# A change to a kernel

A Trainium2 kernel in Tile for eight cores. Each change is traced through the code before it is run; then its result is given, and at the end why.

## The inputs

From the reference program:

~~~python
D_MODEL = 2048
BATCH = 1
SEQ = 256
DEPTH = 2
HEAD_V = 128
N_HEADS_TOTAL = D_MODEL // HEAD_V
DIFF_HEADS = N_HEADS_TOTAL // 2
GLA_HEADS = N_HEADS_TOTAL // 4
RET_HEADS = N_HEADS_TOTAL - DIFF_HEADS - GLA_HEADS
DIFF_QK = HEAD_V // 2
GLA_DK = HEAD_V // 2
GLA_DV = HEAD_V
GLA_GATE_RANK = 16
GLA_TAU = 16.0
GLA_CHUNK = 32
RET_DK = HEAD_V // 2
RET_DV = HEAD_V
RET_CHUNK = 64
ROPE_BASE = 10000.0
N_BUCKETS = 32
MAX_DISTANCE = 128
Q_BLOCK = 128
D_FF = ((8 * D_MODEL // 3 + 255) // 256) * 256
CONV_W = 3
EPS = 1e-6
DIFF_W = DIFF_HEADS * HEAD_V
GLA_W = GLA_HEADS * GLA_DV
RET_W = RET_HEADS * RET_DV
MIX_W = DIFF_W + GLA_W + RET_W
IN_SPLITS = (DIFF_HEADS * 2 * DIFF_QK, DIFF_HEADS * 2 * DIFF_QK, DIFF_W,
             GLA_HEADS * GLA_DK, GLA_HEADS * GLA_DK, GLA_W, GLA_W, GLA_GATE_RANK, GLA_GATE_RANK,
             RET_HEADS * RET_DK, RET_HEADS * RET_DK, RET_W, RET_W)
IN_W = sum(IN_SPLITS)
kernel_name = 'hybrid_parallel_head_encoder'
def setup_float32(seed: int = 0) -> dict:
    key = jax.random.key(0)
    ks = jax.random.split(key, 16)
    nrm = jax.random.normal
    base_logit = jnp.log(2.0 ** (5.0 + jnp.arange(RET_HEADS, dtype=F32)) - 1.0)
    return {
        'x': nrm(ks[0], (BATCH, SEQ, D_MODEL), F32),
        'ln1_g': 1.0 + 0.02 * nrm(ks[1], (DEPTH, D_MODEL), F32),
        'w_in': nrm(ks[2], (DEPTH, D_MODEL, IN_W), F32) * D_MODEL ** -0.5,
        'diff_lambda': 0.1 * nrm(ks[3], (DEPTH, 4, DIFF_QK), F32),
        'rel_bias': 0.5 * nrm(ks[4], (N_BUCKETS, DIFF_HEADS), F32),
        'gla_gate_w': nrm(ks[5], (DEPTH, 2, GLA_GATE_RANK, GLA_HEADS * GLA_DK), F32) * GLA_GATE_RANK ** -0.5,
        'gla_gate_b': 0.1 * nrm(ks[6], (DEPTH, 2, GLA_HEADS * GLA_DK), F32),
        'ret_decay_logit': base_logit + 0.05 * nrm(ks[7], (DEPTH, 2, RET_HEADS), F32),
        'head_gain': 1.0 + 0.02 * nrm(ks[8], (DEPTH, MIX_W), F32),
        'w_o': nrm(ks[9], (DEPTH, MIX_W, D_MODEL), F32) * MIX_W ** -0.5,
        'ln2_g': 1.0 + 0.02 * nrm(ks[10], (DEPTH, D_MODEL), F32),
        'w_up': nrm(ks[11], (DEPTH, D_MODEL, 2 * D_FF), F32) * D_MODEL ** -0.5,
        'conv_w': nrm(ks[12], (DEPTH, CONV_W, 2 * D_FF), F32) * CONV_W ** -0.5,
        'conv_b': 0.02 * nrm(ks[13], (DEPTH, 2 * D_FF), F32),
        'w_down': nrm(ks[14], (DEPTH, D_FF, D_MODEL), F32) * D_FF ** -0.5,
        'final_g': 1.0 + 0.02 * nrm(ks[15], (D_MODEL,), F32),
    }
def setup_float32(seed=0):
    import zlib
    import numpy as np
    out = dict(_drawn_inputs(seed))
    spreads = {}
    factors = {'gla_gate_b': 3.44, 'head_gain': 3.025, 'ln2_g': 2.965, 'conv_b': 2.854, 'final_g': 2.744}
    for name, (base, spread) in spreads.items():
        noise = np.random.default_rng([zlib.crc32(name.encode()), seed]).standard_normal(out[name].shape)
        drawn = base * np.exp(spread * noise) if base else spread * noise
        out[name] = __import__('jax').numpy.asarray(drawn.astype(out[name].dtype))
    for name, factor in factors.items():
        out[name] = (out[name] * factor).astype(out[name].dtype)
    return out
def setup_inputs():
    return {k: jnp.asarray(v).astype(jnp.bfloat16) for k, v in setup_float32(0).items()}
~~~

## The kernel

This version passes the check below. Parts that the changes do not touch are left out, as marked.

~~~python
import math
import numpy as np
import ml_dtypes
import concourse.bass as bass
from concourse import mybir
BF = mybir.dt.bfloat16
F32 = mybir.dt.float32
AF = mybir.ActivationFunctionType
OP = mybir.AluOpType
AX = mybir.AxisListType
GROUP = [list(range(8))]
D = 2048
T = 256
FF = 5632
FC = 704
EPS = 1e-6
NBF = ml_dtypes.bfloat16
LN_EXP_SET = "natural_log_exp_and_others"
def input_shard_spec():
    cores = ("core_a", "core_b", "hbm")
    return {
        "w_o": (None, None, cores),
        "w_down": (None, None, cores),
        "rel_bias": (None, cores),
        "final_g": (cores,),
    }
def _buckets():
    rel = np.arange(-(T - 1), T, dtype=np.int32)
    half, max_exact = 16, 8
    ret = np.where(rel > 0, half, 0)
    n = np.abs(rel)
    nf = np.maximum(n, 1).astype(np.float32)
    large = max_exact + (
        np.log(nf / np.float32(max_exact)) / np.float32(math.log(128 / max_exact)) * np.float32(half - max_exact)
    ).astype(np.int32)
    large = np.minimum(large, half - 1)
    return ret + np.where(n < max_exact, n, large)
def _constants():
    p = np.arange(128)
    ident = np.eye(128)
    flip = np.eye(128)[::-1]
    small = np.concatenate([ident, flip], 1)
    inv = 1.0 / (np.float32(10000.0) ** np.linspace(0.0, 1.0, 32, dtype=np.float32))
    ang = np.arange(T, dtype=np.float32)[None, :] * inv[:, None].astype(np.float32)
    cos = np.concatenate([np.cos(ang), np.cos(ang)], 0)
    sin = np.concatenate([np.sin(ang), -np.sin(ang)], 0)
# ... lines 47 to 66 left out
def kernel(tc, ins, outs):
    from contextlib import ExitStack
    with ExitStack() as es:
        _kernel(tc, ins, outs, es)
def _kernel(tc, ins, outs, es):
    nc = tc.nc
    V, A, PE, SP, G = nc.vector, nc.scalar, nc.tensor, nc.sync, nc.gpsimd
# ... lines 74 to 76 left out
    wk = es.enter_context(tc.sbuf_pool(name="wk", bufs=1))
    wk2 = es.enter_context(tc.sbuf_pool(name="wk2", bufs=2))
    ps = es.enter_context(tc.psum_pool(name="ps", bufs=8))
    def bank(name="bk"):
        return ps.tile([128, 512], F32, name=name, tag="b")
    def bank16(name="bk16"):
        return ps.tile([128, 1024], BF, name=name, tag="b")
    started = set()
    def mm(out, lhsT, rhs, bk, stop=True, pin=False, quad=None):
        key = (id(bk), quad)
        first = key not in started
        started.add(key)
        keep.append(bk)
        pin_(PE.matmul(out, lhsT=lhsT, rhs=rhs, start=first, stop=stop, skip_group_check=True))
    def pin_(i_):
        return tc.keep_in_program_order(i_)
# ... lines 93 to 101 left out
    xt = [gp.tile([128, D], BF, name=f"xt{t}", tag=f"hgt{3 + t}") for t in range(2)]
    SP.dma_start(out=xt[0][:], in_=x[0, 0:128, :])
    small = cst.tile([128, 256], BF, name="small")
    A.dma_start(out=small[:], in_=d_small[:, :])
    ident, flip = small[:, 0:128], small[:, 128:256]
    lnrows = cst.tile([64, 128], BF, name="lnrows")
    SP.dma_start(out=lnrows[0:32], in_=ins["ln1_g"].rearrange("l (k p) -> (l k) p", p=128))
    SP.dma_start(out=lnrows[32:64], in_=ins["ln2_g"].rearrange("l (k p) -> (l k) p", p=128))
    SP.dma_start(out=xt[1][:], in_=x[0, 128:256, :])
    rb_ = cst.tile([32, 1], BF, name="rb_")
    A.dma_start(out=rb_[:], in_=ins["rel_bias"][:, :])
    oh = cst.tile([32, 512], BF, name="oh")
    A.dma_start(out=oh[:], in_=d_oh[:, :])
# ... lines 115 to 119 left out
    cols = cst.tile([128, 8], F32, name="cols")
    kind = cst.tile([128, 2, 256], BF, name="kind")
    SP.dma_start(out=cols[:], in_=d_cols[bass.ds(kindr, 1)].rearrange("a p c -> p (a c)"))
    base = wk.tile([128, 128], F32, name="base", tag="md")
    G.iota(base[:], pattern=[[1, 128]], base=0, channel_multiplier=-1, allow_small_or_imprecise_dtypes=True)
    prow = cst.tile([1, 8, 64], BF, name="prow")
    G.dma_start(out=prow[:].rearrange("p a b -> p (a b)"), in_=ins["diff_lambda"][:, :, :].rearrange("a b c -> (a b c)").unsqueeze(0))
    dl = cst.tile([1, 4], BF, name="dl")
    G.dma_start(out=dl[:], in_=ins["ret_decay_logit"][:, :, :].rearrange("a b h -> (a b) h")[:, bass.ds(hr, 1)].rearrange("a h -> h a"))
    gw = []
    for l in range(2):
        g_ = cst.tile([32, 128], BF, name=f"gw{l}")
# ... lines 132 to 135 left out
    gb = cst.tile([2, 2, 64], BF, name="gb")
    G.dma_start(out=gb[:], in_=ins["gla_gate_b"][:, :, bass.ds(hr * 64, 64)])
    hg = cst.tile([4, 128], BF, name="hg")
    G.dma_start(out=hg[0:2], in_=ins["head_gain"][:, bass.ds(pid * 128, 128)])
    G.dma_start(out=hg[2:4], in_=ins["head_gain"][:, bass.ds(pid * 128 + 1024, 128)])
    lno = cst.tile([4, 2, 128], BF, name="lno")
    G.dma_start(out=lno[0:2], in_=ins["ln1_g"][:, bass.ds(pid * 256, 256)].rearrange("l (m p) -> l m p", m=2))
    G.dma_start(out=lno[2:4], in_=ins["ln2_g"][:, bass.ds(pid * 256, 256)].rearrange("l (m p) -> l m p", m=2))
    cwa = wp.tile([8, FC], BF, name="cwa", tag="w_dn0")
    cwg = wp.tile([8, FC], BF, name="cwg", tag="w_dn1")
# ... lines 146 to 149 left out
    cwh = cst.tile([8, 128], BF, name="cwh")
    chain = []
    gates = {}
    SYNC = lambda: mybir.DependencyInfo(mybir.DependencyClass.Sync, mybir.DependencyReason.DATA)
    def ldw(out, in_, depth=2, gate=None):
        i_ = SP.dma_start(out=out, in_=in_)
        if len(chain) >= depth:
            tc.add_manual_dep(i_.ins, chain[-depth].ins.name, SYNC(), reason="bounded weight queue")
        chain.append(i_)
        if gate is not None:
            gates.setdefault(gate, []).append(i_)
    def event(gate, ins):
        for d in gates.get(gate, []):
            tc.add_manual_dep(d.ins, ins.ins.name, SYNC(), reason="weights behind an exchange")
    def load_w_in(l):
        v = w_in[l].rearrange("(r m p) c -> m p r c", m=2, p=128)
        ga = wp.tile([128, 16, 32], BF, name="w_ga")
        qk = wp.tile([128, 16, 128], BF, name="w_qk")
        dqk = wp.tile([128, 16, 256], BF, name="w_dqk")
        vv = wp.tile([128, 16, 256], BF, name="w_vv")
        lr = wp.tile([128, 16, 128], BF, name="w_lr")
        def ld(*parts, gate=(), depth=3 if l == 0 else 2):
            for m in range(2):
                for dst, c0, off, n in parts:
                    src = v[m][:, :, off:off + n] if isinstance(off, int) else v[m][:, :, bass.ds(off, n)]
                    ldw(dst[:, 8 * m:8 * m + 8, c0:c0 + n], src, depth=depth, gate=gate[0] if gate else None)
                    gate = gate[1:]
        ld((ga, 0, 4608, 32), gate=(None, "h4") if l else (), depth=4)
        ld((qk, 0, lin, 64), (qk, 64, lin + 256, 64), gate=("h5",) if l else (), depth=4 if l else 3)
        if l == 0:
            SP.dma_start(out=kind[:].rearrange("p a b -> p (a b)"), in_=d_kind[bass.ds(kindr, 1)].rearrange("a p c -> p (a c)"))
        if l == 0:
            ld((dqk, 0, pid * 128, 128), (dqk, 128, pid * 128 + 1024, 128))
        else:
            for h, g_ in ((0, "dp"), (4, "d")):
                ldw(dqk[:, h:h + 4, 0:128], v[0][:, h:h + 4, bass.ds(pid * 128, 128)], depth=3, gate=g_)
            for m, e in ((0, 1), (1, 0), (1, 1)):
                ldw(dqk[:, 8 * m:8 * m + 8, 128 * e:128 * e + 128], v[m][:, :, bass.ds(pid * 128 + 1024 * e, 128)], depth=3)
        ld((vv, 128, lin2 + 512, 128), (vv, 0, pid * 128 + 2048, 128), depth=3)
        ld((lr, 0, lin2 + 1024, 128), depth=3)
        return ga, qk, dqk, vv, lr
    def load_w_o(l):
        v = ins["w_o"][l].rearrange("(k p) c -> p k c", p=128)
        out = []
        for h in range(2):
            t_ = wp.tile([128, 8, 256], BF, name=f"w_o{h}")
            ldw(t_[:], v[:, 8 * h:8 * h + 8, :])
            out.append(t_)
        return out
    def load_w_up(l):
        v = w_up[l].rearrange("(r m p) c -> m p r c", m=2, p=128)
        gate = {(0, 0, 0, 1): "ml0", (0, 0, 1, 0): "o0", (0, 0, 1, 1): "o0", (1, 0, 0, 1): "ml1", (1, 0, 1, 0): "o1", (1, 0, 1, 1): "o1"}
        out = []
        for h, (c0, n, hole) in enumerate(((0, 384, 0), (384, 320, 64))):
            ts = []
            for m in range(2):
                t_ = wp.tile([128, 8, 2 * n + hole], BF, name=f"w_up{h}{m}")
                for ag in range(2):
                    o = ag * (n + hole)
                    src = v[m][:, :, bass.ds(pid * FC + ag * FF + c0, n)]
                    if (h, m, ag) == (0, 0, 0):
                        ldw(t_[:, 0:6, o:o + n], src[:, 0:6])
                        ldw(t_[:, 6:8, o:o + n], src[:, 6:8], gate="md0" if l == 0 else "ml1")
                    elif (l, h, m, ag) == (1, 0, 0, 1):
                        ldw(t_[:, 0:6, o:o + n], src[:, 0:6], gate="ml1")
                        ldw(t_[:, 6:8, o:o + n], src[:, 6:8], gate="o1q")
                    else:
                        ldw(t_[:, :, o:o + n], src, gate=gate.get((l, h, m, ag)))
                ts.append(t_)
            out.append(ts)
        return out
    def load_w_down(l):
        v = ins["w_down"][l].rearrange("(r q) c -> q r c", r=8)
        out = []
        for i in range(5):
            t_ = wp.tile([128, 8, 256], BF, name=f"w_dn{i}")
            ldw(t_[:], v[128 * i:128 * i + 128])
            out.append(t_)
        hh = wp.tile([128, 4, 256], BF, name="w_dnh")
        for e in range(2):
            ldw(hh[64 * e:64 * e + 64], v[640:704].rearrange("q (r e) c -> e q r c", e=2)[e])
        out.append(hh)
        return out
    W = {}
    W[0] = [load_w_in(0)]
    xs = wk.tile([128, 2, 256], BF, name="xs", tag="pay")
    SP.dma_start(out=xs[:], in_=x[0].rearrange("(t p) d -> p t d", p=128)[:, :, bass.ds(pid * 256, 256)])
    fgb = cst.tile([128, 256], BF, name="fgb")
    SP.dma_start(out=fgb[:], in_=ins["final_g"][:].partition_broadcast(128))
    W[0] += [load_w_o(0), load_w_up(0)]
    ones2 = cst.tile([128, 256], BF, name="ones")
    V.memset(ones2[:], 1.0)
    ones = ones2[:, 0:128]
    ones32 = cst.tile([128, 128], F32, name="ones32")
    V.memset(ones32[:], 1.0)
    isret = cols[:, 5:6]
    epsc = cst.tile([128, 1], F32, name="epsc")
    V.memset(epsc[:], EPS)
    rels, msks = [], []
    for e in range(2):
        rl = cst.tile([128, 256], F32, name=f"rel{e}")
        sg_ = 1.0 if e == 0 else -1.0
        V.tensor_scalar(rl[:, 0:128], base[:], sg_, 0.0, op0=OP.mult, op1=OP.max)
        V.tensor_scalar(rl[:, 128:256], base[:], sg_, 128.0, op0=OP.mult, op1=OP.add)
        mk = cst.tile([128, 128], BF, name=f"msk{e}")
        V.tensor_scalar(mk[:], base[:], 0.0, None, op0=OP.is_ge if e == 0 else OP.is_le)
        rels.append(rl[:])
        msks.append(mk[:])
    id32 = cst.tile([128, 128], F32, name="id32")
    V.tensor_copy(id32[:], ident)
    selt = cst.tile([128, 4, 128], BF, name="selt")
    for e in range(2):
        idv = ident[:, 64 * e:64 * e + 64]
        V.tensor_copy(selt[:, 2 * e].rearrange("p (d c) -> p d c", d=2), idv.unsqueeze(1).to_broadcast([128, 2, 64]))
        sw = selt[:, 2 * e + 1].rearrange("p (d c) -> p d c", d=2)
        V.tensor_copy(sw[:, :, 0:32], idv[:, 32:64].unsqueeze(1).to_broadcast([128, 2, 32]))
        V.tensor_copy(sw[:, :, 32:64], idv[:, 0:32].unsqueeze(1).to_broadcast([128, 2, 32]))
    sel = [selt[:, i] for i in range(4)]
    ss0 = wk.tile([128, 2], F32, name="ss0")
    junk = gp.tile([128, D], BF, name="junk", tag="hgt2")
    for t in range(2):
        tc.keep_in_program_order(A.activation(junk[:], xt[t][:], AF.Square, accum_out=ss0[:, t:t + 1]))
    lng = cst.tile([128, 64], F32, name="lng")
    pb = bank16()
    pin_(PE.transpose(pb[:, 0:64], lnrows[:], ident[0:64, 0:64]))
    V.tensor_copy(lng[:], pb[:, 0:64])
    bk = bank()
    pin_(PE.matmul(bk[0:1, :], lhsT=rb_[:], rhs=oh[:], start=True, stop=True))
    br = wk.tile([1, 512], BF, name="br", tag="P")
    V.tensor_scalar(br[:], bk[0:1, :], 8.0, None, op0=OP.mult)
    scr = nc.dram_tensor("bias_scr", [1, 512], BF)
    hank = cst.tile([128, 2, 256], BF, name="hank")
    A.dma_start(out=scr[:, :], in_=br[:])
    for t in range(2):
        A.dma_start(out=hank[:, t], in_=bass.AP(scr, 128 - 128 * t, [[1, 128], [1, 256]]))
    def rstd_col(ss, n=2):
        ln_ = wk2.tile([128, n], F32, name=f"ln_{n}")
        A.activation(ln_[:], ss, AF.Ln, scale=1.0 / D, bias=epsc[:])
        rc = wk2.tile([128, n], F32, name=f"rc{n}")
        A.activation(rc[:], ln_[:], AF.Exp, scale=-0.5)
        return rc
    def rstd_bcast(rc):
        dg = wk.tile([128, 2, 128], F32, name="dg", tag="la_az")
        for t in range(2):
            V.tensor_scalar(dg[:, t], id32[:], rc[:, t:t + 1], None, op0=OP.mult)
        b = bank("rbk")
        pin_(PE.matmul(b[:, 0:256], lhsT=ones32[:], rhs=dg[:].rearrange("p t c -> p (t c)"), start=True, stop=True))
        rb = wk.tile([128, 256], F32, name="rb")
        A.copy(rb[:], b[:, 0:256])
        return rb
    xg0 = [gp.tile([128, 8, 256], BF, name=f"xin{m}", tag=f"xd{m}") for m in range(2)]
    P_ = {}
    rp = wk.tile([32, 4, 32], BF, name="rp")
    V.tensor_copy(rp[:], ident[0:32, 0:32].unsqueeze(1).to_broadcast([32, 4, 32]))
    def warm(n):
        t = bank("warm")
        for _ in range(n):
            pin_(PE.matmul(t[:, 0:256], lhsT=ones, rhs=ones2[:], start=True, stop=True))
    def prep_gate():
        tg = bank()
        for l in range(2):
            mm(tg[:, 128 * l:128 * l + 128], rp[:].rearrange("p a b -> p (a b)"), gw[l][:], tg)
        P_["gw"] = cst.tile([128, 2, 128], BF, name="gw4")
        V.tensor_copy(P_["gw"][:].rearrange("p a b -> p (a b)"), tg[:, 0:256])
    pbs = [bank16() for _ in range(4)]
    for t in range(2):
# ... lines 316 to 320 left out
    for kt in range(16):
        r, m = kt // 2, kt % 2
        src = pbs[kt // 4][:, 256 * (kt % 4):256 * (kt % 4) + 256]
        if kt < 6 or kt % 2 == 0:
            V.tensor_scalar(xg0[m][:, r], src, lng[:, kt:kt + 1], None, op0=OP.mult)
        else:
            A.activation(xg0[m][:, r], src, AF.Copy, scale=lng[:, kt:kt + 1])
    rc = rstd_col(ss0[:])
    def hn_sq(o_ps, tag):
        sq = wk.tile([128, 256], BF, name="sq_" + tag, tag=tag)
        A.activation(sq[:], o_ps, AF.Square)
        return sq
    def hn_sum(sq):
        b = bank("hn")
        pin_(PE.matmul(b[:, 0:256], lhsT=ones, rhs=sq[:], start=True, stop=True))
        return b
    def hn_rs(b, tag):
        ln_ = wk.tile([128, 256], F32, name="rs_" + tag, tag=tag)
        A.activation(ln_[:], b[:, 0:256], AF.Ln, scale=1.0 / 128, bias=epsc[:])
        A.activation(ln_[:], ln_[:], AF.Exp, scale=-0.5)
        return ln_
    def sigmoid_of(z, shape, tagp):
        zc = wk2.tile(shape, F32, name=f"{tagp[:2]}_zc")
        c_ = V.tensor_scalar(zc[:], z, -44.0, None, op0=OP.max)
        A.activation(zc[:], zc[:], AF.Exp, scale=-1.0)
        A.activation(zc[:], zc[:], AF.Ln, bias=1.0)
        sg = wk2.tile(shape, BF, name=f"{tagp[:2]}_sg")
        A.activation(sg[:], zc[:], AF.Exp, scale=-1.0)
        return sg
    def log_sigmoid(out, z, shape, tagp):
        az = wk.tile(shape, F32, name=f"{tagp}_az")
        V.tensor_scalar(az[:], z, -40.0, None, op0=OP.max)
        A.activation(az[:], az[:], AF.Exp, scale=-1.0)
        A.activation(az[:], az[:], AF.Ln, bias=1.0)
        V.scalar_tensor_tensor(out, in0=az[:], scalar=-1.0, in1=z, op0=OP.mult, op1=OP.min)
    def prep_head():
        t = bank16()
        pin_(PE.transpose(t[:, 0:4], hg[:], ident[0:4, 0:4]))
        hgc = P_["hgc"] = cst.tile([128, 4], F32, name="hgc")
        V.tensor_copy(hgc[:], t[:, 0:4])
        for l in range(2):
            lam_init = 0.8 - 0.6 * math.exp(-0.3 * l)
            V.tensor_scalar(hgc[:, l:l + 1], hgc[:, l:l + 1], 1.0 - lam_init, None, op0=OP.mult)
    def prep_row():
        lpr = wk.tile([1, 4, 64], F32, name="lpr", tag="z")
        pv = prow[:].rearrange("p (b e) c -> p b e c", e=2)
        V.tensor_tensor(lpr[:], pv[:, :, 0], pv[:, :, 1], op=OP.mult)
        lsum = wk.tile([1, 4], F32, name="lsum")
        V.tensor_reduce(lsum[:], lpr[:], axis=AX.X, op=OP.add)
        A.activation(lsum[:], lsum[:], AF.Exp)
        row = wk.tile([1, 8], F32, name="row")
        for l in range(2):
            lam_init = 0.8 - 0.6 * math.exp(-0.3 * l)
            V.scalar_tensor_tensor(row[:, l:l + 1], in0=lsum[:, 2 * l:2 * l + 1], scalar=lam_init, in1=lsum[:, 2 * l + 1:2 * l + 2], op0=OP.add, op1=OP.subtract)
        dlf = wk.tile([1, 4], F32, name="dlf")
        V.tensor_copy(dlf[:], dl[:])
        log_sigmoid(row[:, 2:6], dlf[:], [1, 4], "lg")
        t = bank()
        pin_(PE.matmul(t[:, 0:6], lhsT=ones32[0:1, :], rhs=row[:, 0:6], start=True, stop=True))
        lam = cst.tile([128, 2], F32, name="lam")
        V.tensor_copy(lam[:], t[:, 0:2])
        lg = cst.tile([128, 4], F32, name="lg")
        V.tensor_scalar(lg[:], t[:, 2:6], isret, None, op0=OP.mult)
        P_["lam"], P_["lg"] = lam, lg
    P_["dec"] = {}
    def prep_decay(l):
        lg = P_["lg"]
        dd = []
        for e in range(2):
            ex = wk.tile([128, 256], F32, name="dec_ex", tag="z")
            pin_(A.activation(ex[:], rels[e], AF.Exp, scale=lg[:, 2 * l + e:2 * l + e + 1]))
            d_ = cst.tile([128, 384], BF, name=f"dec{l}{e}")
            eng = G if l == 0 else V
# ... lines 394 to 396 left out
            dd.append(d_)
        P_["dec"][l] = dd
    def prep_conv():
        V.tensor_copy(cwh[:, 0:64], cwa[:, 640:704])
        V.tensor_copy(cwh[:, 64:128], cwg[:, 640:704])
        pb = bank16()
        for i in range(5):
            pin_(PE.transpose(pb[:, 16 * i:16 * i + 8], cwa[:, 128 * i:128 * i + 128], ident[0:8, 0:8]))
            pin_(PE.transpose(pb[:, 16 * i + 8:16 * i + 16], cwg[:, 128 * i:128 * i + 128], ident[0:8, 0:8]))
        pin_(PE.transpose(pb[:, 80:88], cwh[:], ident[0:8, 0:8]))
        cw = cst.tile([128, 12, 8], F32, name="cw")
        V.tensor_copy(cw[:, 0:11].rearrange("p a b -> p (a b)"), pb[:, 0:88])
        P_["cw"] = cw
    def prep_own():
        pb = P_["pb_own"] = bank16()
        for m in range(2):
            for t in range(2):
                pin_(PE.transpose(pb[:, 256 * m + 128 * t:256 * m + 128 * t + 128], xs[:, t, 128 * m:128 * m + 128], ident))
        for m in range(2):
            pin_(PE.transpose(pb[:, 512 + 4 * m:516 + 4 * m], lno[:, m], ident[0:4, 0:4]))
    def prep_own_out():
        pb = P_["pb_own"]
        xo = cst.tile([128, 2, 256], F32, name="xo")
        pin_(V.tensor_copy(xo[:].rearrange("p a b -> p (a b)"), pb[:, 0:512]))
        lnog = cst.tile([128, 2, 4], F32, name="lnog")
        V.tensor_copy(lnog[:].rearrange("p a b -> p (a b)"), pb[:, 512:520])
        P_["lnog"], P_["xo"] = lnog, xo
    def in_mix(l, xk, wts):
        ga_w, qk_w, dqk_w, vv_w, lr_w = wts
        b_ga, b_qk, b_d, b_k, b_v = bank("b_ga"), bank("b_qk"), bank("b_d"), bank("b_k"), bank("b_v")
        def go(out, wcol, bk, ms, rs=range(8)):
            for m in ms:
                for r in rs:
                    mm(out, wcol(8 * m + r), xk(m, r), bk, stop=(m, r) == (1, 7))
        def p_ga(ms):
            for m in ms:
                for r in range(8):
                    j = r % 4
                    mm(b_ga[32 * j:32 * j + 32, 0:256], ga_w[:, 8 * m + r], xk(m, r), b_ga, stop=m == 1 and r >= 4, quad=j)
        p_qk = lambda ms: go(b_qk[:, 0:256], lambda k: qk_w[:, k], b_qk, ms)
        p_dq = lambda ms: go(b_d[:, 0:256], lambda k: dqk_w[:, k, 0:128], b_d, ms)
        p_dk = lambda ms: go(b_k[:, 0:256], lambda k: dqk_w[:, k, 128:256], b_k, ms)
        p_lr = lambda ms, rs=range(8): go(b_qk[:, 256:512], lambda k: lr_w[:, k], b_qk, ms, rs)
        def p_v(t, ms=(0, 1)):
            for m in ms:
                for r in range(8):
                    mm(b_v[:, 256 * t:256 * t + 256], xk(m, r)[:, 128 * t:128 * t + 128], vv_w[:, 8 * m + r], b_v, stop=(m, r) == (1, 7))
        R = {}
        def e_ga():
            ga = wk.tile([128, 256], BF, name="ga")
            V.tensor_tensor(ga[:], b_ga[:, 0:256], rb[:], op=OP.mult)
            R["ga"] = ga
        def e_qk():
            qk = wk.tile([128, 256], BF, name="qk")
            V.tensor_tensor(qk[:], b_qk[:, 0:256], rb[:], op=OP.mult)
            rt = wk.tile([128, 2, 256], BF, name="rt")
            V.tensor_tensor(rt[:, 0], qk[:], kind[:, 0], op=OP.mult)
            V.tensor_tensor(rt[:, 1], qk[:], kind[:, 1], op=OP.mult)
            R["rt"] = rt
        def s_z():
            b_z = bank("b_z")
            mm(b_z[:, 0:256], P_["gw"][:, l], R["ga"][:], b_z, stop=False)
            mm(b_z[:, 0:256], gb[:].rearrange("p a b -> p (a b)"), ident[0:2, l:l + 1].to_broadcast([2, 256]), b_z)
            az = wk.tile([128, 256], F32, name="la_az")
            A.activation(az[:], b_z[:, 0:256], AF.Abs)
            A.activation(az[:], az[:], AF.Exp, scale=-1.0)
            A.activation(az[:], az[:], AF.Ln, bias=1.0)
            R["z"] = b_z, az
        def s_scan():
            b_z, az = R["z"]
            la = R["la"] = wk.tile([128, 256], F32, name="la")
            V.scalar_tensor_tensor(la[:], in0=b_z[:, 0:256], scalar=0.0, in1=az[:], op0=OP.min, op1=OP.subtract)
            P = wk.tile([128, 256], F32, name="P")
            V.tensor_tensor_scan(P[:], data0=ones2[:], data1=la[:], initial=0.0, op0=OP.mult, op1=OP.add)
            R["P"] = P
        def s_decay():
            P = R["P"]
            la = R["la"]
            Q = wk.tile([128, 256], F32, name="Q")
            V.scalar_tensor_tensor(Q[:], in0=la[:], scalar=cols[:, 3:4], in1=P[:], op0=OP.mult, op1=OP.add)
            fb = wk.tile([128, 2], F32, name="fb")
            for t in range(2):
                V.tensor_scalar(fb[:, t:t + 1], P[:, 127:128], cols[:, 6 + t:7 + t], None, op0=OP.mult)
            W1 = wk.tile([128, 256], BF, name="W1")
            for t in range(2):
                A.activation(W1[:, 128 * t:128 * t + 128], Q[:, 128 * t:128 * t + 128], AF.Exp, scale=cols[:, 7 - t:8 - t], bias=fb[:, t:t + 1])
            dd = wk.tile([128, 2, 128], F32, name="dd", tag="la_mz")
            for t in range(2):
                V.tensor_scalar(dd[:, t], Q[:, 128 * t:128 * t + 128], Q[:, 128 * t + 63:128 * t + 64], 640.0, op0=OP.subtract, op1=OP.min)
            V.tensor_scalar(dd[:], dd[:], -640.0, None, op0=OP.max)
            E = wk.tile([128, 2, 256], BF, name="E")
            for e in range(2):
                A.activation(E[:, e], dd[:].rearrange("p a b -> p (a b)"), AF.Exp, scale=cols[:, 1 + e:2 + e])
            R["W1"], R["E"] = W1, E
        def s_rot():
            b_r = bank("b_r")
            for e in range(2):
                for s in range(2):
                    mm(b_r[:, 256 * e:256 * e + 256], sel[2 * e + s], R["rt"][:, s], b_r, stop=s == 1)
            rot = wk.tile([128, 2, 256], BF, name="rot")
            A.copy(rot[:].rearrange("p a b -> p (a b)"), b_r[:])
            R["rot"] = rot
        def s_scores():
            rot = R["rot"]
            X1 = wk.tile([128, 2, 256], BF, name="X1")
            Xd = wk.tile([128, 2, 256], BF, name="Xd")
# ... lines 503 to 505 left out
            for e in range(2):
                b_s = bank("b_s")
                rows = slice(64 * e, 64 * e + 64)
                jt, it = (0, 1) if e == 0 else (1, 0)
                mm(b_s[:, 0:128], Xd[rows, 1, 0:128], Xd[rows, 0, 0:128], b_s)
                mm(b_s[:, 128:256], X1[rows, 1, 128 * jt:128 * jt + 128], X1[rows, 0, 128 * it:128 * it + 128], b_s)
                mm(b_s[:, 256:384], Xd[rows, 1, 128:256], Xd[rows, 0, 128:256], b_s)
                s_ = wk.tile([128, 384], BF, name=f"S{e}")
                i_ = V.tensor_tensor(s_[:], b_s[:, 0:384], P_["dec"][l][e][:], op=OP.mult)
                R["S"].append(s_)
        def e_v():
            vv = wk.tile([128, 2, 256], BF, name="vv")
            A.activation(vv[:, 0], b_v[:, 0:256], AF.Copy, scale=rc[:, 0:1])
            A.activation(vv[:, 1], b_v[:, 256:512], AF.Copy, scale=rc[:, 1:2])
            R["vv"] = vv
        def e_lr():
            rr = wk.tile([128, 256], BF, name="rr")
            V.tensor_tensor(rr[:], b_qk[:, 256:512], rb[:], op=OP.mult)
            R["rr"] = rr, sigmoid_of(rr[:], [128, 256], f"mg{l}")
        def e_gate():
            rr, sg = R["rr"]
            gr = wk.tile([128, 256], BF, name="gr")
            V.tensor_tensor(gr[:], rr[:], R["og"][:], op=OP.mult)
            event(f"ml{l}", pin_(V.tensor_tensor(ml[:], gr[:], sg[:], op=OP.mult)))
        def s_lin():
            S, vv = R["S"], R["vv"]
            b_o = R["b_o"] = bank("b_o")
            v0, v1 = vv[:, 0, 128:256], vv[:, 1, 128:256]
            mm(b_o[:, 0:256], v0, S[0][:, 0:256], b_o)
            mm(b_o[:, 0:256], v1, S[1][:, 128:384], b_o)
            mm(b_o[:, 128:256], v1, S[0][:, 256:384], b_o)
            mm(b_o[:, 0:128], v0, S[1][:, 0:128], b_o)
            R["sq_l"] = hn_sq(b_o[:, 0:256], "qk")
        def n_lin():
            R["hn_l"] = hn_sum(R["sq_l"])
        def e_lin():
            b_o = R["b_o"]
            rs = hn_rs(R["hn_l"], "z")
            og = R["og"] = wk.tile([128, 256], BF, name="og", tag="la_mz")
            V.scalar_tensor_tensor(og[:], in0=b_o[:, 0:256], scalar=P_["hgc"][:, 2 + l:3 + l], in1=rs[:], op0=OP.mult, op1=OP.mult)
        def e_d():
            dqk = wk.tile([128, 2, 256], BF, name="dqk")
            for e in range(2):
                V.tensor_tensor(dqk[:, e], (b_d, b_k)[e][:, 0:256], rb[:], op=OP.mult)
            R["dqk"] = dqk
        def s_bias():
            b_ss = R["b_ss"] = [bank("b_ds0"), bank("b_ds1")]
            for s in range(2):
                for t in range(2):
                    mm(b_ss[s][:, 256 * t:256 * t + 256], flip, hank[:, t], b_ss[s], stop=False)
        def s_diff():
            dqk, b_ss = R["dqk"], R["b_ss"]
            for t in range(2):
                for s in range(2):
                    rows = slice(64 * s, 64 * s + 64)
                    mm(b_ss[s][:, 256 * t:256 * t + 256], dqk[rows, 0, 128 * t:128 * t + 128], dqk[rows, 1, :], b_ss[s])
        def s_soft():
            b_ss = R["b_ss"]
            mx = wk.tile([128, 2, 2], F32, name="mx")
            zz = wk.tile([128, 2, 2], F32, name="zz")
            ee = wk.tile([128, 2, 2, 256], BF, name="ee")
            for s in range(2):
                b_s = b_ss[s]
                V.tensor_reduce(mx[:, s], b_s[:].rearrange("p (t j) -> p t j", t=2), axis=AX.X, op=OP.max)
                V.tensor_scalar(mx[:, s], mx[:, s], -0.125, None, op0=OP.mult)
                for t in range(2):
                    A.activation(ee[:, s, t], b_s[:, 256 * t:256 * t + 256], AF.Exp, scale=0.125, bias=mx[:, s, t:t + 1], accum_out=zz[:, s, t:t + 1])
            rz = wk.tile([128, 2, 2], F32, name="rz")
            V.reciprocal(rz[:], zz[:])
            V.tensor_scalar(rz[:, 1], rz[:, 1], P_["lam"][:, l:l + 1], None, op0=OP.mult)
            R["pp"] = []
            for t in range(2):
                t2 = wk2.tile([128, 256], BF, name="t2")
                V.tensor_scalar(t2[:], ee[:, 1, t], rz[:, 1, t:t + 1], None, op0=OP.mult)
                pp = wk2.tile([128, 256], BF, name="pp")
                V.scalar_tensor_tensor(pp[:], in0=ee[:, 0, t], scalar=rz[:, 0, t:t + 1], in1=t2[:], op0=OP.mult, op1=OP.subtract)
                R["pp"].append(pp)
        def s_pT():
            pT = R["pT"] = wk.tile([128, 2, 256], BF, name="pT")
            b_t = bank16("b_t")
            for t in range(2):
                for j in range(2):
                    pin_(PE.transpose(b_t[:, 256 * t + 128 * j:256 * t + 128 * j + 128], R["pp"][t][:, 128 * j:128 * j + 128], ident))
            for t in range(2):
                V.tensor_copy(pT[:, :, 128 * t:128 * t + 128], b_t[:, 256 * t:256 * t + 256].rearrange("p (j i) -> p j i", j=2))
        def s_diff2():
            vv, pT = R["vv"], R["pT"]
            b_o2 = R["b_o2"] = bank("b_o2")
            for j in range(2):
                mm(b_o2[:, 0:256], vv[:, j, 0:128], pT[:, j], b_o2, stop=j == 1)
            R["sq_d"] = hn_sq(b_o2[:, 0:256], "hn_sq")
        def n_diff():
            R["hn_d"] = hn_sum(R["sq_d"])
        def e_diff():
            b_o2 = R["b_o2"]
            rs = hn_rs(R["hn_d"], "hn_rs")
            i_ = V.scalar_tensor_tensor(md[:], in0=b_o2[:, 0:256], scalar=P_["hgc"][:, l:l + 1], in1=rs[:], op0=OP.mult, op1=OP.mult)
            event(f"ml{l}", i_)
            event(f"md{l}", i_)
        if l == 0:
            rc, md, ml = yield
            warm(10)
            rb = rstd_bcast(rc)
            p_ga((0, 1))
            e_ga()
# ... lines 611 to 631 left out
            s_scores()
            p_lr((0,))
            s_pT()
            p_lr((1,), range(4))
            s_diff2()
            p_lr((1,), range(4, 8))
            n_diff()
            e_diff()
# ... lines 640 to 646 left out
        else:
# ... lines 648 to 650 left out
            p_qk((1,))
            rb = rstd_bcast(rc)
            e_ga()
            p_dq((0,))
            s_z()
            e_qk()
            p_dk((0,))
            s_scan()
            s_rot()
            s_bias()
            p_dq((1,))
            p_dk((1,))
            e_d()
            s_diff()
            s_soft()
            s_decay()
            p_v(0, (0,))
            p_v(1, (0,))
            s_scores()
            p_v(0, (1,))
            p_v(1, (1,))
            e_v()
            s_pT()
            p_lr((0,))
            s_diff2()
            s_lin()
            p_lr((1,), range(3))
            n_diff()
            e_diff()
            p_lr((1,), range(3, 6))
            n_lin()
            e_lin()
            p_lr((1,), range(6, 8))
            e_lr()
            e_gate()
        warm(16)
        yield
    def scaled_residual(gcols):
        xog = [wk.tile([128, 256], F32, name=f"xog{m}", tag="PQ"[m]) for m in range(2)]
        for m in range(2):
            tc.keep_in_program_order(V.tensor_scalar(xog[m][:], P_["xo"][:, m], gcols[m], None, op0=OP.mult))
        return xog
    def x_exchange(cc, sems, gate, pieces, gcols, xog, xg, st):
        pay = wk.tile([128, 2, 256], BF, name="pay")
        pst = wk2.tile([128, 2], F32, name="pst")
        sq = wk.tile([128, 2, 256], BF, name="sq")
        xo = P_["xo"]
        part = []
        for j, (m, a, z, bk) in enumerate(pieces):
            p_ = V.scalar_tensor_tensor(pay[:, m, a:z], in0=bk, scalar=gcols[m], in1=xog[m][:, a:z], op0=OP.mult, op1=OP.add)
            event(gate + "pq"[j == 1] if j else "", p_)
            dst = xg[m][:, :, a:z]
            inc = cc.remote_dma_broadcast_einops(dst, pay[:, m, a:z], remote_sem=sems[j], repeat="R p f -> S p R f")
            cc.wait_inc(sems[j], inc, acquire=[dst])
            part.append((a, z, bk))
            if z == 256:
                for a_, z_, b_ in part:
                    V.tensor_tensor(xo[:, m, a_:z_], b_, xo[:, m, a_:z_], op=OP.add)
                A.activation(sq[:, m], xo[:, m], AF.Square)
                part = []
        return sq, pst, gate
    def x_stats(cc, sem, sq, pst, gate, st):
        b = bank("b_st")
        for t in range(2):
            for m in range(2):
                mm(b[:, t:t + 1], sq[:, m, 128 * t:128 * t + 128], ones2[:, 0:1], b, stop=m == 1)
        event(gate, V.tensor_copy(pst[:], b[:, 0:2]))
        inc = cc.remote_dma_broadcast_einops(st[:], pst[:], remote_sem=sem, repeat="R p f -> S p R f")
        cc.wait_inc(sem, inc, acquire=[st[:]])
        ss = wk2.tile([128, 2], F32, name="ss")
        V.tensor_reduce(ss[:], st[:].rearrange("p r t -> p t r"), axis=AX.X, op=OP.add)
        return rstd_col(ss[:])
    def x_bufs(name):
        return [gp.tile([128, 8, 256], BF, name=f"{name}{m}") for m in range(2)], gp.tile([128, 8, 2], F32, name=f"{name}st")
    xk = lambda m, r: xg0[m][:, r]
    mixer = in_mix(0, xk, W[0][0])
    next(mixer)
    for l in range(2):
        md = wk.tile([128, 256], BF, name="md")
        ml = wk.tile([128, 256], BF, name="ml")
        gd = gp.tile([128, 8, 256], BF, name="gd", tag="hgt0")
        gl = gp.tile([128, 8, 256], BF, name="gl", tag="hgt1")
        xg, st = x_bufs("xo")
        with tc.collective(replica_groups=GROUP, shared_outs=[gd[:], gl[:], xg[0][:], xg[1][:], st[:]], sems=6) as cc:
# ... lines 735 to 738 left out
            if l == 0:
# ... lines 740 to 742 left out
                W[1] = [load_w_in(1)]
            lnog, xo, cw = P_["lnog"], P_["xo"], P_["cw"]
            gcol_o = [lnog[:, m, 2 + l:3 + l] for m in range(2)]
            xog = scaled_residual(gcol_o)
# ... lines 747 to 749 left out
            def w_o_half(h, g_, order):
                for js in order:
                    for r in range(8):
                        for j in js:
                            m, a, z = pc[j]
                            mm(b_w[j][:, 0:z - a], wo[h][:, r, 128 * m:128 * m + 128], g_[:, r, a:z], b_w[j], stop=h == 1 and r == 7)
            w_o_half(0, gd, ((0, 1), (2,)))
            def pieces_o():
                for j, (m, a, z) in enumerate(pc):
                    w_o_half(1, gl, ((j,),))
                    yield m, a, z, b_w[j][:, 0:z - a]
# ... lines 761 to 764 left out
        wu = W[l][2]
        b_u = [None] * 6
        def up(i, m):
            if b_u[i] is None:
                b_u[i] = bank(f"b_u{i}")
            w_ = wu[i // 3][m]
            for r in range(8):
                stop = m == 1 and r == 7
                rhs = xg[m][:, r]
                if i == 5:
                    mm(b_u[5][:, 0:256], w_[:, r, 256:384], rhs, b_u[5], stop=stop)
                else:
                    for ag in range(2):
                        c = 384 * ag + 128 * (i % 3)
                        mm(b_u[i][:, 256 * ag:256 * ag + 256], w_[:, r, c:c + 128], rhs, b_u[i], stop=stop)
        cv = lambda n, tap: cw[:, n, (3 * l + tap if tap < 3 else 6 + l):(3 * l + tap if tap < 3 else 6 + l) + 1]
        def glu(i):
            n = 2 if i < 5 else 1
            u = wk2.tile([128, 2, 258], F32, name="u")
            V.memset(u[:, :, 0:1], 0.0)
            V.memset(u[:, :, 257:258], 0.0)
            V.tensor_tensor(u[:, 0:n, 1:257], b_u[i][:, 0:256 * n].rearrange("p (g c) -> p g c", g=n), rb[:].unsqueeze(1).to_broadcast([128, n, 256]), op=OP.mult)
            c3 = [None, None]
            for ag in reversed(range(n)):
                ci = 2 * i + ag if i < 5 else 10
                c1 = wk2.tile([128, 256], F32, name=f"c1{ag}")
                A.activation(c1[:], u[:, ag, 1:257], AF.Identity, scale=cv(ci, 1), bias=cv(ci, 3))
                V.scalar_tensor_tensor(c1[:], in0=u[:, ag, 0:256], scalar=cv(ci, 0), in1=c1[:], op0=OP.mult, op1=OP.add)
                c_ = wk2.tile([128, 256], BF, name=f"c3{ag}")
                V.scalar_tensor_tensor(c_[:], in0=u[:, ag, 2:258], scalar=cv(ci, 2), in1=c1[:], op0=OP.mult, op1=OP.add)
                c3[ag] = c_
                if ag == n - 1:
                    sg = sigmoid_of(c_[:], [128, 256], "ff")
            if i < 5:
                ag_ = wk2.tile([128, 256], BF, name="agp")
                V.tensor_tensor(ag_[:], c3[0][:], c3[1][:], op=OP.mult)
                event(f"h{i}" if l == 0 else "", V.tensor_tensor(hx[i][:], ag_[:], sg[:], op=OP.mult))
            else:
                gs = wk.tile([64, 256], BF, name="gs")
# ... lines 804 to 806 left out
        for i in range(2):
            up(i, 0)
        rb = rstd_bcast(rc)
        for i in range(2, early):
            up(i, 0)
        hg_ = [gp.tile([128, 8, 256], BF, name=f"hgt{i}") for i in range(6)]
        hx = [wk.tile([128 if i < 5 else 64, 256], BF, name=f"hx{i}", tag=("md", "ml", "W1", "gr", "hx4", "hx5")[i]) for i in range(6)]
        xd, sd = x_bufs("xd")
        ysd = gp.tile([128, 3, 8], F32, name="ysd")
        wd = W[l][3]
        hh = hg_[5][:].rearrange("p (r e) c -> p r e c", e=2)
        with tc.collective(replica_groups=GROUP, shared_outs=[t_[:] for t_ in hg_] + [xd[0][:], xd[1][:], sd[:], ysd[:]], sems=11 + l) as cc:
# ... lines 819 to 836 left out
            def dn(js, i):
                for r in range(8 if i < 5 else 4):
                    w_ = wd[i][:, r]
                    h_ = hg_[i][:, r] if i < 5 else hh[:, r, 0]
                    for j in js:
                        m, a, z = pc[j]
                        lhs, rhs = (w_, h_) if l == 0 else (h_, w_)
                        mm(b_y[j][:, 0:z - a], lhs[:, 128 * m:128 * m + 128], rhs[:, a:z], b_y[j], stop=i == 5 and r == 3, pin=True)
            if l == 0:
                T0, T1 = (0, 1), (2, 3)
# ... lines 847 to 852 left out
            def pieces_d():
                for j, (m, a, z) in enumerate(pc):
                    for js, i in order[j]:
                        dn(js, i)
                    yield m, a, z, b_y[j][:, 0:z - a]
# ... lines 858 to 863 left out
            else:
                py = wk.tile([128, 2, 256], BF, name="py", tag="pay")
                ys = wk.tile([128, 3], F32, name="ys")
                jk = wk.tile([128, 256], BF, name="jk", tag="hn_sq")
# ... lines 868 to 871 left out
                def finish(t):
                    oo = gp.tile([128, D], BF, name=f"oo{t}", tag=f"hgt{3 + t}")
                    ss = wk2.tile([128, 1], F32, name="yss")
# ... lines 875 to 897 left out
~~~

## The check

Each version is built for the chip and then run in the instruction-level simulator with its race detector on. The run must end, and the outputs must be finite and agree with the reference within bounds. A version can fail by a data race, a semaphore race, a deadlock, NaN or inf, wrong values, a read of memory that it has not written, or a refusal by the build. The simulator fills memory that was never written with NaN and refuses most reads of bytes that still belong to an earlier tile. Tile gives a tile its slot at its first write; tiles of one tag take their slots in the order in which the code first writes them, while other ready work may be reordered; a deadlock over slots is found when the kernel is built.

## Change 1, to the kernel above

~~~diff
--- before.py
+++ after.py
@@ -208,11 +208,12 @@
                     o = ag * (n + hole)
                     src = v[m][:, :, bass.ds(pid * FC + ag * FF + c0, n)]
                     if (h, m, ag) == (0, 0, 0):
-                        ldw(t_[:, 0:6, o:o + n], src[:, 0:6])
-                        ldw(t_[:, 6:8, o:o + n], src[:, 6:8], gate="md0" if l == 0 else "ml1")
+                        c_ = 6 - l
+                        ldw(t_[:, 0:c_, o:o + n], src[:, 0:c_])
+                        ldw(t_[:, c_:8, o:o + n], src[:, c_:8], gate="md0" if l == 0 else "ml1")
                     elif (l, h, m, ag) == (1, 0, 0, 1):
-                        ldw(t_[:, 0:6, o:o + n], src[:, 0:6], gate="ml1")
-                        ldw(t_[:, 6:8, o:o + n], src[:, 6:8], gate="o1q")
+                        ldw(t_[:, 0:5, o:o + n], src[:, 0:5], gate="ml1")
+                        ldw(t_[:, 5:8, o:o + n], src[:, 5:8], gate="o1q")
                     else:
                         ldw(t_[:, :, o:o + n], src, gate=gate.get((l, h, m, ag)))
                 ts.append(t_)
@@ -276,7 +277,7 @@
     bk = bank()
     pin_(PE.matmul(bk[0:1, :], lhsT=rb_[:], rhs=oh[:], start=True, stop=True))
     br = wk.tile([1, 512], BF, name="br", tag="P")
-    V.tensor_scalar(br[:], bk[0:1, :], 8.0, None, op0=OP.mult)
+    V.tensor_copy(br[:], bk[0:1, :])
     scr = nc.dram_tensor("bias_scr", [1, 512], BF)
     hank = cst.tile([128, 2, 256], BF, name="hank")
     A.dma_start(out=scr[:, :], in_=br[:])
@@ -545,40 +546,37 @@
             V.scalar_tensor_tensor(og[:], in0=b_o[:, 0:256], scalar=P_["hgc"][:, 2 + l:3 + l], in1=rs[:], op0=OP.mult, op1=OP.mult)
         def e_d():
             dqk = wk.tile([128, 2, 256], BF, name="dqk")
-            for e in range(2):
-                V.tensor_tensor(dqk[:, e], (b_d, b_k)[e][:, 0:256], rb[:], op=OP.mult)
+            V.scalar_tensor_tensor(dqk[:, 0], in0=b_d[:, 0:256], scalar=0.125, in1=rb[:], op0=OP.mult, op1=OP.mult)
+            V.tensor_tensor(dqk[:, 1], b_k[:, 0:256], rb[:], op=OP.mult)
             R["dqk"] = dqk
         def s_bias():
             b_ss = R["b_ss"] = [bank("b_ds0"), bank("b_ds1")]
-            for s in range(2):
-                for t in range(2):
-                    mm(b_ss[s][:, 256 * t:256 * t + 256], flip, hank[:, t], b_ss[s], stop=False)
+            for t in range(2):
+                for s in range(2):
+                    mm(b_ss[t][:, 256 * s:256 * s + 256], flip, hank[:, t], b_ss[t], stop=False)
         def s_diff():
             dqk, b_ss = R["dqk"], R["b_ss"]
             for t in range(2):
                 for s in range(2):
                     rows = slice(64 * s, 64 * s + 64)
-                    mm(b_ss[s][:, 256 * t:256 * t + 256], dqk[rows, 0, 128 * t:128 * t + 128], dqk[rows, 1, :], b_ss[s])
+                    mm(b_ss[t][:, 256 * s:256 * s + 256], dqk[rows, 0, 128 * t:128 * t + 128], dqk[rows, 1, :], b_ss[t])
         def s_soft():
             b_ss = R["b_ss"]
-            mx = wk.tile([128, 2, 2], F32, name="mx")
-            zz = wk.tile([128, 2, 2], F32, name="zz")
             ee = wk.tile([128, 2, 2, 256], BF, name="ee")
-            for s in range(2):
-                b_s = b_ss[s]
-                V.tensor_reduce(mx[:, s], b_s[:].rearrange("p (t j) -> p t j", t=2), axis=AX.X, op=OP.max)
-                V.tensor_scalar(mx[:, s], mx[:, s], -0.125, None, op0=OP.mult)
-                for t in range(2):
-                    A.activation(ee[:, s, t], b_s[:, 256 * t:256 * t + 256], AF.Exp, scale=0.125, bias=mx[:, s, t:t + 1], accum_out=zz[:, s, t:t + 1])
-            rz = wk.tile([128, 2, 2], F32, name="rz")
-            V.reciprocal(rz[:], zz[:])
-            V.tensor_scalar(rz[:, 1], rz[:, 1], P_["lam"][:, l:l + 1], None, op0=OP.mult)
             R["pp"] = []
             for t in range(2):
+                mx = wk2.tile([128, 2], F32, name="mx")
+                zz = wk2.tile([128, 2], F32, name="zz")
+                rz = wk2.tile([128, 2], F32, name="rz")
+                V.tensor_reduce(mx[:], b_ss[t][:].rearrange("p (s j) -> p s j", s=2), axis=AX.X, op=OP.max, negate=True)
+                for s in range(2):
+                    A.activation(ee[:, t, s], b_ss[t][:, 256 * s:256 * s + 256], AF.Exp, bias=mx[:, s:s + 1], accum_out=zz[:, s:s + 1])
+                V.reciprocal(rz[:], zz[:])
+                V.tensor_scalar(rz[:, 1:2], rz[:, 1:2], P_["lam"][:, l:l + 1], None, op0=OP.mult)
                 t2 = wk2.tile([128, 256], BF, name="t2")
-                V.tensor_scalar(t2[:], ee[:, 1, t], rz[:, 1, t:t + 1], None, op0=OP.mult)
+                V.tensor_scalar(t2[:], ee[:, t, 1], rz[:, 1:2], None, op0=OP.mult)
                 pp = wk2.tile([128, 256], BF, name="pp")
-                V.scalar_tensor_tensor(pp[:], in0=ee[:, 0, t], scalar=rz[:, 0, t:t + 1], in1=t2[:], op0=OP.mult, op1=OP.subtract)
+                V.scalar_tensor_tensor(pp[:], in0=ee[:, t, 0], scalar=rz[:, 0:1], in1=t2[:], op0=OP.mult, op1=OP.subtract)
                 R["pp"].append(pp)
         def s_pT():
             pT = R["pT"] = wk.tile([128, 2, 256], BF, name="pT")
@@ -671,16 +669,17 @@
             p_v(1, (1,))
             e_v()
             s_pT()
-            p_lr((0,))
+            p_lr((0,), range(4))
             s_diff2()
+            p_lr((0,), range(4, 8))
             s_lin()
-            p_lr((1,), range(3))
+            p_lr((1,), range(2))
             n_diff()
             e_diff()
-            p_lr((1,), range(3, 6))
+            p_lr((1,), range(2, 5))
             n_lin()
             e_lin()
-            p_lr((1,), range(6, 8))
+            p_lr((1,), range(5, 8))
             e_lr()
             e_gate()
         warm(16)
~~~

### Trace

1. The hunks in diff order.
   - `load_w_up`: the (0,0,0) pieces split at `c_ = 6 - l`, and the layer 1 (0,0,1) pieces at 5 instead of 6. Gates are kept.
   - `br`: `V.tensor_copy` replaces the multiplication by 8.
   - `e_d`: the query half goes through `scalar_tensor_tensor` with 0.125.
   - `s_bias`, `s_diff`: banks are indexed by `t` and half-banks by `s`; before it was the reverse.
   - `s_soft`: one loop over `t`; `mx`, `zz`, `rz` become [128,2] tiles of `wk2`; `ee` is indexed [t, s]; `negate=True` replaces a separate multiply.
   - Layer 1 schedule: the `p_lr` pieces are cut at other places.

2. Weight split. For l = 0, `c_` is 6, so the slices 0:6 and 6:8 and the gate "md0" are as before. For l = 1, `c_` is 5: slices 0:5 and 5:8 cover r = 0..7 once, on both destination and source. The (1,0,0,1) branch also covers 0:5 and 5:8. The number of `ldw` calls, their place in `chain` and their gates are unchanged, so the dependency graph has the same shape. Only bytes move from one transfer to another, and every byte read by `up` is still written.

3. Scale of the logits. Before: flip times `hank` gave 8·bias, `s_diff` added q·k, and Exp used scale 0.125. Now `br` holds the bias itself, `e_d` makes q/8, and the bank holds q·k/8 + bias, with Exp at scale 1. Factors 8 and 1/8 are powers of two, so bf16 rounding is unaffected in the normal range. The new `scalar_tensor_tensor` has one PSUM input (`b_d`) and one SBUF input (`rb`), which is within the limit of one PSUM tensor input. `hank` has no other printed reader. Values agree.

4. Accumulation flags in the regrouped banks. Can a start flag clear a partial sum? `mm` keys on `(id(bk), quad)`. For t = 0: (s=0) has start=True and clears the bits of bank b_ds0; (s=1) has start=False on columns 256:512, whose bits are clear, so it overwrites. Then t = 1 does the same in b_ds1. In `s_diff` all four have start=False and add to the bias. The calls are pinned in program order, so the sums are right if each write lands alone.

5. Does each write land alone? Row tiles must be followed. In `s_bias` the operands `flip` and `hank[:, t]` cover 128 partitions, so the whole array is used. In `s_diff`, `rows = slice(64 * s, 64 * s + 64)`: contraction is 64, so s = 0 occupies array rows 0-63 and s = 1 rows 64-127. The trips are:
   - t=0, s=0: rows 0-63, output `b_ss[0][:, 0:256]`.
   - t=0, s=1: rows 64-127, output `b_ss[0][:, 256:512]`.
   - t=1, s=0: rows 0-63, output `b_ss[1][:, 0:256]`.
   - t=1, s=1: rows 64-127, output `b_ss[1][:, 256:512]`.

   Each pair is adjacent on the tensor queue, writes all 128 output partitions, and lies in one 2 KiB bank (256 fp32 columns each, 1 KiB halves).

6. Is there something between the two matmuls of a pair that orders them? The Trainium skill's tensor-engine page states that matmuls whose operands lie in distinct row groups run concurrently, starting about 4 ns apart. In-order start and end do not keep 256 streamed columns from overlapping. The skill's PSUM page states that different row tiles may not access one PSUM bank at the same time, that software must synchronise them, and that two such TensorE writes of one tiling mode into one bank and quadrant raise `PSUM_COLLISION`; disjoint columns do not excuse it, since the collision is per bank and quadrant. `pin_` fixes issue order only. Tile's bank tracking serialises pairs of different engines, but gives two TensorE instructions queue order only, which is not enough across row tiles. No wait stands between s = 0 and s = 1: both depend on the same `dqk` writes and the same bank's bias.

7. Did the earlier text have this pair? It wrote `b_ss[s]`, so rows 0-63 always went to b_ds0 and rows 64-127 to b_ds1: each row tile had its own bank. `s_scores` does likewise, with `b_s = bank("b_s")` inside the loop over `e`, and `rows = slice(64 * e, ...)`. The regrouping by `t` removes that separation. The suspicion stands: at both layers wherever `s_diff` runs, two unordered writes meet in one bank and in all four quadrants.

8. `s_soft`. `mx` is the negated maximum over 256 columns for each s, used as bias; exponents are at most 0. `accum_out=zz[:, s:s + 1]` fills both columns before `V.reciprocal`. `rz[:, 1:2]` is then scaled by lambda, and `pp` subtracts the second map from the first, as before. Each of the three new tags takes two slots of `wk2`; the t = 0 tiles are last read in making `t2` and `pp`, so the next layer can take the slots. `P_["lam"]` was read at the same function before. VectorE and ScalarE reads of one bank are different-engine pairs, which Tile orders. `prep_row` is partly left out; its printed part defines `lam`.

9. Layer 1 order. `p_lr((0,))` covers 0:4 and 4:8; `p_lr((1,))` covers 0:2, 2:5, 5:8. Sixteen matmuls, the last at (1,7) with stop=True, all before `e_lr`. The banks `b_t`, `b_o2`, `b_o` and the two "hn" are first written in the same order as before, so they take their slots in the same order.

10. Weighing. The arithmetic, flags, splits and slots hold. One fault is present on every schedule: the s = 0 and s = 1 matmuls of `s_diff` go from different row tiles into one bank with nothing between them. It is met first at layer 0. The forecast is a PSUM bank conflict reported as a data race; the remaining doubt is whether the detector follows two tensor-engine writes at row-tile granularity.

Verdict before the run: it fails with a data race (chance of passing: 14 in 100).

### Result

The version failed with a data race.

~~~text
concourse.bass_interp.WorkerRaceCondition: Worker process crashed during simulation: 1 (exit code 1), 2 (exit code 1), 3 (exit code 1), 4 (exit code 1), 5 (exit code 1), 6 (exit code 1), 7 (exit code 1), 8 (exit code 1)
Worker 1 raised bass_rust.PsumBankConflict: PSUM bank conflict (core 0): PE WRITE(b_ds0_487) and the earlier PE WRITE(b_ds0_487) both use PSUM bank 0, partitions 0-31, and nothing orders them: the earlier instruction is PE instruction #246 and engine PE is only synchronized with PE instructions through #234. PSUM collision: two Tensor Engine matmuls from different row tiles (stationary operands at SBUF partitions 0 and 64, tiling mode 64x128) write the same PSUM bank quadrant (partitions 0-127 and 0-127) without ordering. The PE array runs different row tiles of one tiling mode concurrently; o [cut]
Prior Instruction I-499 :  PE Matmult wait:S[DVE_88]>=64 out=[dt.float32@b_ds0_487_set:[[512, 128], [1, 256]]] in=[dt.bfloat16@dqk_484_set+256:[[512, 64], [1, 256]], dt.bfloat16@dqk_484_set:[[512, 64], [1, 128]]] start_tensor_calc=False stop_tensor_calc=True tile_size=(64, 128) tile_position=(0, 0) ldweights=False  layer=timed_kernel
Current Instruction I-500 :  PE Matmult out=[dt.float32@b_ds0_487_set+256:[[512, 128], [1, 256]]] in=[dt.bfloat16@dqk_484_set+33024:[[512, 64], [1, 256]], dt.bfloat16@dqk_484_set+32768:[[512, 64], [1, 128]]] start_tensor_calc=False stop_tensor_calc=True tile_size=(64, 128) tile_position=(64, 0) ldweights=False  update:S[PE_88]+=2 layer=timed_kernel
Prior Instruction Traceback:
File "kernel.py", line 70, in kernel
_kernel(tc, ins, outs, es)
File "kernel.py", line 734, in _kernel
mixer.send((rc, md, ml))
File "kernel.py", line 624, in in_mix
s_diff()
~~~

## Trying a fix

Steps 5 to 7 found it: I-499 at tile position (0, 0) and I-500 at (64, 0) are `s_diff`'s s = 0 and s = 1 at t = 0, both in b_ds0_487. Each row tile can again have its own bank; re-indexing adds no wait or bank.

~~~diff
--- before.py
+++ after.py
@@ -554,5 +554,5 @@
             for t in range(2):
                 for s in range(2):
-                    mm(b_ss[t][:, 256 * s:256 * s + 256], flip, hank[:, t], b_ss[t], stop=False)
+                    mm(b_ss[s][:, 256 * t:256 * t + 256], flip, hank[:, t], b_ss[s], stop=False)
         def s_diff():
             dqk, b_ss = R["dqk"], R["b_ss"]
@@ -560,5 +560,5 @@
                 for s in range(2):
                     rows = slice(64 * s, 64 * s + 64)
-                    mm(b_ss[t][:, 256 * s:256 * s + 256], dqk[rows, 0, 128 * t:128 * t + 128], dqk[rows, 1, :], b_ss[t])
+                    mm(b_ss[s][:, 256 * t:256 * t + 256], dqk[rows, 0, 128 * t:128 * t + 128], dqk[rows, 1, :], b_ss[s])
         def s_soft():
             b_ss = R["b_ss"]
@@ -569,7 +569,8 @@
                 zz = wk2.tile([128, 2], F32, name="zz")
                 rz = wk2.tile([128, 2], F32, name="rz")
-                V.tensor_reduce(mx[:], b_ss[t][:].rearrange("p (s j) -> p s j", s=2), axis=AX.X, op=OP.max, negate=True)
                 for s in range(2):
-                    A.activation(ee[:, t, s], b_ss[t][:, 256 * s:256 * s + 256], AF.Exp, bias=mx[:, s:s + 1], accum_out=zz[:, s:s + 1])
+                    b_s = b_ss[s][:, 256 * t:256 * t + 256]
+                    V.tensor_reduce(mx[:, s:s + 1], b_s.rearrange("p (o j) -> p o j", o=1), axis=AX.X, op=OP.max, negate=True)
+                    A.activation(ee[:, t, s], b_s, AF.Exp, bias=mx[:, s:s + 1], accum_out=zz[:, s:s + 1])
                 V.reciprocal(rz[:], zz[:])
                 V.tensor_scalar(rz[:, 1:2], rz[:, 1:2], P_["lam"][:, l:l + 1], None, op0=OP.mult)
~~~

Rows 0-63 now write only b_ds0 and rows 64-127 only b_ds1, at both layers, as in the passing version. Each bank's first bias matmul still starts it. The softmax stays per t, with one reduction per (t, s); its reads of a bank from two engines are ordered by Tile. No tile or bank is added. Remaining risks are the one-row view of the reduction and an untested part of the change that the first fault hid. Chance of passing: 90 in 100.

The patched version passed the check.

The run confirms that each row tile keeping its own bank clears the conflict; the patched version was not run on a chip. The patch cures the fault. It gives up grouping the banks by `t` and the single reduction over both maps: Tile now orders the t = 0 softmax reads of a bank after the t = 1 matmul into it. The scaling, split and schedule hunks passed only together.

## Why change 1 failed

The deciding rule comes from the Trainium skill's PSUM page: two TensorE writes from different row tiles of one tiling mode may not meet unordered in one bank and quadrant, and disjoint columns do not help. Before the change `b_ss[s]` gave each row tile its own bank. On a chip the fault matters too: the page records error 1004 on trn2 from four fp32 columns per matmul, and these have 256. This kernel on a chip: not run.

The trace in hindsight. The forecast was right, and by the right cause. Steps 5 and 6 decided it.

The result settles the doubt in step 10 about detector granularity, and the layer: the traceback's line 624 in `in_mix`, line 626 before the change, lies in the left-out part of the `if l == 0` branch, so it is layer 0.

Step 8 is wrong that `prep_row` is partly left out: it is printed whole, and the left-out lines nearby belong to `prep_decay`. Step 8 is also wrong that all the t = 0 tiles are last read in making `t2` and `pp`: that holds for `rz` only, while `mx` is last read by the Exp activations and `zz` by `V.reciprocal`; its conclusion about the slots stands. Step 9's claim about the order of the slots rests partly on left-out schedule lines; the patched version keeps that schedule and passes.

To carry over. When matmuls on partition slices such as `64 * s` are regrouped across PSUM banks, check that no two matmuls from different row tiles of one tiling mode write the same bank and quadrant unless a wait or an explicit drain orders them, adjacent or not; program order and disjoint columns do not separate them. A bank for each row tile is the simple way.
